# A change to a kernel

A Trainium2 kernel in Tile for eight cores. Each change is traced through the code before it is run; then its result is given, and at the end why.

## The inputs

From the reference program:

~~~python
D_MODEL = 2048
BATCH = 1
SEQ = 256
DEPTH = 2
PLE_DIM = 256
EPS = 1e-6
QBLK = 128
NEG_INF = -1e30
BIG = 1e6
NSA_HEADS = 8
NSA_KV = 2
NSA_GROUP = NSA_HEADS // NSA_KV
NSA_HD = 128
CMP_STRIDE = 16
CMP_LEN = 2 * CMP_STRIDE
SEL_LEN = 64
SEL_TOPK = 16
WIN = 512
N_BRANCH = 3
DIFF_HEADS = 8
DIFF_QK = 64
DIFF_V = 2 * DIFF_QK
A_Q = NSA_HEADS * NSA_HD
A_KV = NSA_KV * NSA_HD
A_GATE = NSA_HEADS * N_BRANCH
B_QK = DIFF_HEADS * 2 * DIFF_QK
B_V = DIFF_HEADS * DIFF_V
ATTN_IN = A_Q + 6 * A_KV + A_GATE + 2 * B_QK + B_V
MIX_OUT = A_Q + B_V
LRU_W = D_MODEL
LRU_BLOCKS = 8
LRU_BW = LRU_W // LRU_BLOCKS
CONV_W = 4
LRU_C = 8.0
D_FF = -(-8 * D_MODEL // (3 * 256)) * 256
N_ATTN = (DEPTH + 1) // 2
N_REC = DEPTH // 2
kernel_name = "hybrid_nsa_diff_rglru_trunk"
~~~

The reference program's inputs, by name, type and shape, before any split over the cores:

~~~text
x: bfloat16 [1, 256, 2048]
p: bfloat16 [2, 1, 256, 256]
g_mix: bfloat16 [2, 2048]
g_ffn: bfloat16 [2, 2048]
g_ple: bfloat16 [2, 2048]
g_final: bfloat16 [2048]
w_in_attn: bfloat16 [1, 2048, 5656]
cmp_pe_k: bfloat16 [1, 32, 128]
cmp_w1_k: bfloat16 [1, 32, 128, 128]
cmp_w2_k: bfloat16 [1, 128, 128]
cmp_pe_v: bfloat16 [1, 32, 128]
cmp_w1_v: bfloat16 [1, 32, 128, 128]
cmp_w2_v: bfloat16 [1, 128, 128]
diff_lq1: bfloat16 [1, 64]
diff_lk1: bfloat16 [1, 64]
diff_lq2: bfloat16 [1, 64]
diff_lk2: bfloat16 [1, 64]
diff_subln: bfloat16 [1, 8, 128]
w_out_attn: bfloat16 [1, 2048, 2048]
w_in_rec: bfloat16 [1, 2048, 4096]
conv_w: bfloat16 [1, 4, 2048]
conv_b: bfloat16 [1, 2048]
lru_wa: bfloat16 [1, 8, 256, 256]
lru_ba: bfloat16 [1, 2048]
lru_wx: bfloat16 [1, 8, 256, 256]
lru_bx: bfloat16 [1, 2048]
lru_lambda: bfloat16 [1, 2048]
w_out_rec: bfloat16 [1, 2048, 2048]
w_ffn_gate: bfloat16 [2, 2048, 5632]
w_ffn_up: bfloat16 [2, 2048, 5632]
w_ffn_down: bfloat16 [2, 5632, 2048]
w_ple_proj: bfloat16 [2, 256, 2048]
w_ple_gate: bfloat16 [2, 2048, 2048]
~~~

## The kernel

This version passes the check below. Parts that the changes do not touch are left out, as marked.

~~~python
import contextlib
import concourse.bass as bass
from concourse import mybir
A8 = ("core_a", "core_b", "hbm")
BF = mybir.dt.bfloat16
HF = mybir.dt.float16
F32 = mybir.dt.float32
I32 = mybir.dt.int32
ACT = mybir.ActivationFunctionType
ALU = mybir.AluOpType
AX = mybir.AxisListType
RG = [list(range(8))]
EPS = 1e-6
NEG = -1e30
def input_shard_spec():
    return {
        "p": (None, None, None, None),
        "g_ffn": (None, A8),
        "g_ple": (None, A8),
        "g_final": (A8,),
        "cmp_pe_k": (None, A8, None),
        "cmp_w1_k": (None, A8, None, None),
# ... lines 23 to 40 left out
def kernel(tc, ins, outs):
    nc = tc.nc
    V, S, PE, GP, SY = nc.vector, nc.scalar, nc.tensor, nc.gpsimd, nc.sync
    es = contextlib.ExitStack()
    with es:
        cst = es.enter_context(tc.sbuf_pool(name="cst", bufs=1))
        wk = es.enter_context(tc.sbuf_pool(name="wk", bufs=2))
        wk1 = es.enter_context(tc.sbuf_pool(name="wk1", bufs=1))
# ... lines 49 to 51 left out
        def acc():
            return pacc.tile([128, 4, 128], F32, name="acc")
        smp = psm.tile([128, 2, 128], F32, name="small")
        def small():
            return smp[:, 0, :]
        def trp(n, dt=BF):
            return ptr.tile([128, 8, 128], dt, name="trp" if dt == BF else "trh", tag="trp")
# ... lines 59 to 61 left out
        identf = cst.tile([128, 128], F32, name="identf")
# ... lines 63 to 65 left out
        ident = cst.tile([128, 128], BF, name="ident")
        V.tensor_copy(ident[:], identf[:])
        identh = cst.tile([128, 128], HF, name="identh")
        V.tensor_copy(identh[:], identf[:])
        onesf = cst.tile([128, 128], F32, name="onesf")
        V.memset(onesf[:], 1.0)
        onec = cst.tile([128, 1], BF, name="onec")
        V.memset(onec[:], 1.0 / 2048.0)
        cmask = cst.tile([128, 128], BF, name="cmask")
# ... lines 75 to 77 left out
        kneg = cst.tile([128, 2, 15], BF, name="kneg")
        kval = cst.tile([128, 2, 15], F32, name="kval")
# ... lines 80 to 85 left out
        SYNC = mybir.DependencyInfo(mybir.DependencyClass.Sync, mybir.DependencyReason.DATA)
        def ld(out, in_, ahead=2, after=None):
            d = SY.dma_start(out=out, in_=in_)
            if len(issued) >= ahead:
                tc.add_manual_dep(d.ins, issued[-ahead], SYNC, reason="pace")
            if after is not None:
                tc.add_manual_dep(d.ins, after.ins.name, SYNC, reason="pace")
            issued.append(d.ins.name)
        def kview(ap):
            return ap.rearrange("(k p) f -> p k f", p=128)
        xN = cst.tile([128, 2, 2048], BF, name="xN", tag="xN")
        xv = ins["x"][0].rearrange("(h p) d -> p h d", p=128)
        win = kview(ins["w_in_attn"][0])
        gm = cst.tile([16, 128], BF, name="gm")
        S.dma_start(out=gm[:], in_=ins["g_mix"][0].rearrange("(j p) -> j p", p=128))
        wkvg = cst.tile([128, 16, 256], BF, name="wkvg", tag="wkvg")
        st = cst.tile([64, 128], BF, name="st")
        GP.memset(st[:], 0.0)
        lq = cst.tile([128, 4, 64], BF, name="lq")
        xs = cst.tile([128, 2, 256], BF, name="xs")
        wqq = cst.tile([128, 4, 16, 128], BF, name="wqq", tag="wqq")
        w1 = cst.tile([128, 2, 4, 128], BF, name="w1")
        w2 = cst.tile([128, 2, 128], BF, name="w2")
        wo = [cst.tile([128, 16, 256], BF, name="wo0", tag="wo"), None]
        CW = (256, 448)
        wgu = [cst.tile([128, 16, 2, CW[c]], BF, name=f"wgu{c}") for c in range(2)]
        wd = [cst.tile([128, 6, 512], BF, name=f"wd{b}") for b in range(4)]
        wgt = cst.tile([128, 16, 2, 64], BF, name="wgt")
        wpg = [None, None]
        wpp = [cst.tile([128, 2, 256], BF, name="wpp0"), None]
        wax = cst.tile([128, 2, 2, 256], BF, name="wax")
        pN = cst.tile([128, 2, 2, 256], BF, name="pN")
# ... lines 118 to 121 left out
        def stage_rows(r0, n, src, eng):
            eng.dma_start(out=st[r0:r0 + n, :], in_=src)
        OFF = (2584, 3608, 4632, 0)
        def load_q(i, b, after=None, ahead=2):
            ld(wqq[:, i, 8 * b:8 * b + 8], win[:, 8 * b:8 * b + 8, bass.ds(pid_s * 128 + OFF[i], 128)], ahead, after)
# ... lines 127 to 146 left out
        def load_gu(i, c):
            n = 8 - 4 * c
            return [(wgu[c][:, n * b:n * b + n, g, :], kview(ins[nm][i])[:, n * b:n * b + n, 256 * c:256 * c + CW[c]])
                    for b in range(2 + 2 * c) for g, nm in enumerate(("w_ffn_gate", "w_ffn_up"))]
        def load_dn(i):
            dn = ins["w_ffn_down"][i]
            out = [(wd[b][:, 0:5, :], dn[0:640, 512 * b:512 * b + 512].rearrange("(k p) f -> p k f", p=128)) for b in range(4)]
            return out + [(wd[b][64:128, 5, :], dn[640:704, 512 * b:512 * b + 512]) for b in range(4)]
        def load_ple(i):
            wpg[i] = cst.tile([128, 16, 256], BF, name=f"wpg{i}", tag="wpg")
            return [
                (wpg[i][:, 8 * b:8 * b + 8], kview(ins["w_ple_gate"][i])[:, 8 * b:8 * b + 8]) for b in range(2)]
        def load_wo(i):
            if i:
                wo[1] = cst.tile([128, 16, 256], BF, name="wo1", tag="wo")
                wpp[1] = cst.tile([128, 2, 256], BF, name="wpp1", tag="sel1")
                pend.append((wpp[1][:], kview(ins["w_ple_proj"][1])))
            src = kview(ins["w_out_rec" if i else "w_out_attn"][0])
            return [(wo[i][:, 8 * b:8 * b + 8], src[:, 8 * b:8 * b + 8]) for b in ((0, 1) if i else (1, 0))]
        class Ev:
            def __init__(self):
                self.t = None
            def set(self):
                self.t = D.t
        class Driver:
            def __init__(self, start):
                self.free = {e: start for e in ("PE", "V", "A", "Q", "D")}
                self.res = {"acc": 5, "trp": 2, "small": 1}
                self.threads, self.n, self.t, self.now = [], 0, start, 0.0
                self.loaded = 75.0
            def spawn(self, gen, pri, t=None):
                self.n += 1
                th = {"r": self.t if t is None else t, "p": pri, "n": self.n, "g": gen, "q": None, "l": 0.2}
                self.threads.append(th)
                self.fetch(th)
            def fetch(self, th):
                self.t = th["r"]
                try:
                    th["q"] = next(th["g"])
                except StopIteration:
                    self.threads.remove(th)
            def start_of(self, th):
                q = th["q"]
                if isinstance(q, tuple):
                    return max(th["r"] + (th["l"] if q[0] != "PE" else 0.0), self.free.get(q[0], 0.0))
                if isinstance(q, str):
                    return max(th["r"], self.now) if self.res[q] else None
                if isinstance(q, float):
                    return max(th["r"], q)
                q = q if isinstance(q, list) else [q]
                if any(e.t is None for e in q):
                    return None
                return max([th["r"]] + [e.t for e in q])
            def step(self):
                best = None
                for th in self.threads:
                    t = self.start_of(th)
                    if t is not None and (best is None or (t, th["p"], th["n"]) < best[0]):
                        best = ((t, th["p"], th["n"]), th)
                if best is None:
# ... lines 207 to 211 left out
                if isinstance(q, tuple):
                    if q[0] == "PE" and t - self.free["PE"] > 0.4:
                        for _ in range(int((t - self.free["PE"]) * WARM / 0.09)):
                            PE.matmul(smp[:, 1, :], ident[:], ident[:], start=True, stop=True)
# ... lines 216 to 221 left out
            def run(self):
                while self.threads:
                    self.step()
        WARM = 0.5
        D = Driver(13.0)
        def free(res):
            D.res[res] += 1
        def v(n):
            return ("V", (64 + n) / 960)
        def a(n):
            return ("A", 0.19 + n / 1200)
        def mms(ops, step=8, cost=0.064):
            for i in range(0, len(ops), step):
                part = ops[i:i + step]
                yield ("PE", cost * len(part))
                for o, l, r, st_, sp in part:
                    PE.matmul(o, l, r, start=st_, stop=sp)
# ... lines 239 to 254 left out
        def newton(x, h, key):
            y = wk1.tile([128, 1], F32, name=f"nw_y{key}{h}")
            q = wk1.tile([128, 1], F32, name=f"nw_q{key}{h}")
            yield v(1)
            V.tensor_scalar(out=y[:].bitcast(I32), in0=x.bitcast(I32), scalar1=-0.5, scalar2=1597463007.0, op0=ALU.mult, op1=ALU.add)
            for c in (-3.0, -12.0):
                yield v(64)
                V.scalar_tensor_tensor(out=q[:], in0=y[:], scalar=y[:, 0:1], in1=x, op0=ALU.mult, op1=ALU.mult)
                yield v(1)
                V.scalar_tensor_tensor(out=y[:], in0=q[:], scalar=c, in1=y[:], op0=ALU.add, op1=ALU.mult)
            return y
        def newton_now(x):
            y = None
            g = newton(x, 0, "x")
            try:
                while True:
                    next(g)
            except StopIteration as e:
                y = e.value
            return y
        gmp = trp(1)
        PE.transpose(gmp[:, 0, 0:16], gm[:], ident[0:16, 0:16])
        gmc = cst.tile([128, 16], F32, name="gmc")
        V.tensor_copy(gmc[:], gmp[:, 0, 0:16])
        jk = cst.tile([128, 2, 2048], HF, name="jk", tag="wpg")
        ssx = cst.tile([128, 2], F32, name="ssx")
        X1 = [cst.tile([128, 16, 128], HF, name=f"X1{h}", tag=f"X1{h}") for h in range(2)]
        for h in range(2):
            S.activation(jk[:, h, :], xN[:, h, :], ACT.Square, accum_out=ssx[:, h:h + 1])
        def x_norm(h):
            vx = wk.tile([128, 1], F32, name="vx")
            V.tensor_scalar(out=vx[:], in0=ssx[:, h:h + 1], scalar1=1.0 / 2048, scalar2=EPS, op0=ALU.mult, op1=ALU.add)
            y = newton_now(vx[:])
            for b in range(2):
                c = slice(1024 * b, 1024 * b + 1024)
                V.tensor_scalar(out=jk[:, h, c], in0=xN[:, h, c], scalar1=y[:, 0:1], scalar2=0.0625, op0=ALU.mult, op1=ALU.mult)
        def x_trans(h):
            tps = [trp(8, HF) for b in range(2)]
            for b in range(2):
                for k in range(8):
                    kk = b * 8 + k
                    PE.transpose(tps[b][:, k, :], jk[:, h, kk * 128:(kk + 1) * 128], identh[:])
            V.tensor_tensor(out=X1[h][:, 0:8, :], in0=tps[0][:],
                            in1=gmc[:, 0:8].unsqueeze(2).broadcast_to([128, 8, 128]), op=ALU.mult)
            for k in range(3, 8):
                S.activation(X1[h][:, 8 + k, :], tps[1][:, k, :], ACT.Copy, scale=gmc[:, 8 + k:9 + k])
            V.tensor_tensor(out=X1[h][:, 8:11, :], in0=tps[1][:, 0:3, :],
                            in1=gmc[:, 8:11].unsqueeze(2).broadcast_to([128, 3, 128]), op=ALU.mult)
# ... lines 303 to 306 left out
        H = [cst.tile([128, 2, 128], F32, name=f"H{h}") for h in range(2)]
        G = [[cst.tile([128, 8, 256], BF, name=f"G{h}{i}") for i in range(2)] for h in range(2)]
        KV = [cst.tile([128, 8, 195], HF, name=f"KV{h}") for h in range(2)]
        ZR = cst.tile([128, 8, 60], F32, name="ZR")
        SS = [[cst.tile([128, 8, 1], F32, name=f"SS{h}{i}") for i in range(6)] for h in range(2)]
        gi = [1, 1]
        def nextbuf(h):
            gi[h] ^= 1
            return G[h][gi[h]]
# ... lines 316 to 319 left out
        dq = [cst.tile([128, 128], HF, name=f"dq{h}") for h in range(2)]
        qa = [cst.tile([128, 128], HF, name=f"qa{h}") for h in range(2)]
        dk = cst.tile([128, 2, 128], HF, name="dk")
        dv = cst.tile([128, 2, 128], HF, name="dv")
        OS = [cst.tile([128, 2, 128], BF, name=f"OS{h}") for h in range(2)]
        rawT = cst.tile([128, 4, 272], HF, name="rawT")
        sel = [cst.tile([128, 4, 128], HF, name=f"sel{h}") for h in range(2)]
        KT = cst.tile([128, 2, 2, 128], HF, name="KT")
        gg = [cst.tile([128, 3], F32, name=f"gg{h}") for h in range(2)]
        vc = cst.tile([128, 128], HF, name="vc")
        Pc = cst.tile([128, 2, 128], HF, name="Pc")
        HID = [cst.tile([128, 6, 128], BF, name=f"HID{h}") for h in range(2)]
        xsel = cst.tile([128, 2, 2, 15, 4], HF, name="xsel")
        zs = cst.tile([128, 60], F32, name="zs")
        kcT = cst.tile([128, 15], HF, name="kcT")
        col = cst.tile([128, 64], F32, name="col")
        subl = cst.tile([128, 1], F32, name="subl")
        lm = cst.tile([128, 8], F32, name="lm")
# ... lines 338 to 342 left out
        E = {}
        R = {}
        def ev(*key):
            if key not in E:
                E[key] = Ev()
            return E[key]
        kcp = []
        def st_kv():
            for h in range(2):
# ... lines 352 to 356 left out
                kvs = wk1.tile([128, 195], HF, name=f"kvs{h}")
# ... lines 358 to 360 left out
                E[("kv", h)] = yield from gather(KV[h][:], kvs[:], 195)
                ev("kvsent", h).set()
        def st_small():
            yield 15.0
# ... lines 365 to 370 left out
            free("trp")
            ev("col").set()
            V.tensor_scalar(out=subl[:], in0=col[:, 44:45], scalar1=0.05, scalar2=None, op0=ALU.mult)
            for i in range(2):
                yield ("V", 0.3)
                lj = wk1.tile([128, 64], F32, name="lj")
# ... lines 377 to 382 left out
            V.tensor_scalar(out=lm[:, 5:6], in0=lm[:, 4:5], scalar1=-0.2, scalar2=None, op0=ALU.add)
            ev("lam").set()
        QT = {0: 13.9, 1: 18.6, 3: 22.0, 2: 25.4}
        def st_proj():
            for i in (0, 1, 3, 2):
# ... lines 388 to 390 left out
                for h in range(2):
                    if i == 0 and h == 1:
                        yield 14.3
                    ops = []
# ... lines 395 to 397 left out
                    yield from mms(ops, 8, 0.068)
                    D.spawn(st_projout(i, h, ps), 1)
        def st_projout(i, h, ps):
            yield 0.0
# ... lines 402 to 413 left out
            if h == 1:
                free("acc")
                if i == 2:
                    load_rec()
            ev("q", i, h).set()
        def st_prep(h):
            yield ev("kvsent", h)
# ... lines 421 to 429 left out
            free("trp")
            ev("raw", h).set()
            yield v(128)
            V.tensor_copy(sel[h][:], kvf[:, 512:1536].rearrange("p (u x) -> p u x", u=4)[:, :, bass.ds(grp_v * 128, 128)])
            yield v(3)
            gt = wk1.tile([128, 3], F32, name=f"gt{h}")
# ... lines 436 to 445 left out
            free("trp")
            ev("KT", h).set()
            yield v(3)
            V.tensor_scalar(out=gg[h][:], in0=gt[:], scalar1=0.5, scalar2=0.5, op0=ALU.mult, op1=ALU.add)
            ev("gg", h).set()
        def st_cmp():
            yield [ev("raw", 0), ev("raw", 1), ev("col")]
# ... lines 453 to 467 left out
            z = cst.tile([128, 2, 15], F32, name="z")
            zt = cst.tile([128, 2, 15], F32, name="zt")
# ... lines 470 to 481 left out
            gz = cst.tile([128, 2, 15], HF, name="gz")
# ... lines 483 to 490 left out
            V.tensor_scalar(out=kcT[:], in0=ps[:, 0, 0:15], scalar1=0.5, scalar2=None, op0=ALU.mult)
            ev("kcT").set()
            yield v(128)
            V.tensor_scalar(out=vc[0:15, :], in0=ps[0:15, 1, :], scalar1=0.5, scalar2=None, op0=ALU.mult)
            free("acc")
            ev("vc").set()
        def scores(h, c, lhs, rhs, P, mx, sm, done):
            yield "acc"
            ps = acc()
# ... lines 500 to 509 left out
            free("acc")
            done.set()
        def st_diff(h):
            nk = 128 * (h + 1)
            mx = wk1.tile([128, 2], F32, name=f"mxd{h}")
            sm = wk1.tile([128, 2], F32, name=f"smd{h}")
            P = wk1.tile([128, 2, 128 * (h + 1)], HF, name=f"Pd{h}", tag=f"gs{h}")
            yield [ev("q", 0, h)] + [ev("q", 1, kt) for kt in range(h + 1)]
            done = [Ev(), Ev()]
            for c in range(2):
                D.spawn(scores(h, c, lambda c: dq[h][64 * c:64 * c + 64, :], lambda c, kt: dk[64 * c:64 * c + 64, kt, :],
                               P, mx, sm, done[c]), 1 + h)
            yield done + [ev("lam")]
            rc = wk1.tile([128, 2], F32, name=f"rcd{h}")
            yield v(2)
# ... lines 525 to 537 left out
            PT = wk1.tile([128, 2, 128], HF, name=f"PTd{h}", tag=f"dg{h}")
# ... lines 539 to 545 left out
            oj = wk1.tile([128, 128], F32, name=f"oj{h}", tag=f"ts{h}")
            so = wk1.tile([128, 1], F32, name=f"so{h}")
# ... lines 548 to 552 left out
            ob = wk1.tile([128, 128], BF, name=f"ob{h}")
# ... lines 554 to 563 left out
            E[("od", h)] = yield from gather(G[h][1][:, :, 128:256], OS[h][:, 1, :], 128)
            ev("odsent", h).set()
        def st_nsa(h):
            nk = 128 * (h + 1)
            mx = wk1.tile([128, 3], F32, name=f"mxn{h}")
            sm = wk1.tile([128, 3], F32, name=f"smn{h}")
            P = wk1.tile([128, 2, 128 * (h + 1)], HF, name=f"Pn{h}", tag=f"th{h}")
            yield [ev("q", 3, h)] + [ev("KT", kt) for kt in range(h + 1)]
            done = [Ev(), Ev()]
            for c in range(2):
                D.spawn(scores(h, c, lambda c: qa[h][:], lambda c, kt: KT[:, c, kt, :], P, mx, sm, done[c]), 2 + h)
            yield done + [ev("gg", h)]
            rc = wk1.tile([128, 3], F32, name=f"rcn{h}")
            yield v(2)
# ... lines 578 to 591 left out
            PT = wk1.tile([128, 5, 128], HF, name=f"PTn{h}")
# ... lines 593 to 603 left out
            sc = wk1.tile([128, 15], F32, name=f"sc{h}")
# ... lines 605 to 607 left out
            yield a(15)
            S.activation(sc[:], sc[:], ACT.Exp, accum_out=sm[:, 2:3])
            yield v(1)
            V.reciprocal(rc[:, 2:3], sm[:, 2:3])
            yield v(1)
            V.tensor_tensor(out=rc[:, 2:3], in0=rc[:, 2:3], in1=gg[h][:, 0:1], op=ALU.mult)
            yield v(70)
            V.scalar_tensor_tensor(out=Pc[:, h, 0:15], in0=sc[:], scalar=rc[:, 2:3], in1=kval[:, h, :], op0=ALU.mult, op1=ALU.mult)
            yield "trp"
            yield ("PE", 0.12)
            tp = trp(1, HF)
            PE.transpose(tp[:, 0, :], Pc[:, h, :], identh[:])
            yield v(64)
            V.tensor_copy(PT[:, n, :], tp[:, 0, :])
            free("trp")
            yield ev("vc")
            yield "acc"
            yield ("PE", 0.11 * (n + 1))
            ps = acc()
            m = 0
            for c in range(2):
                for kt in range(h + 1):
                    PE.matmul(ps[:, 0, :], sel[kt][:, 2 * c + 1, :], PT[:, m, :], start=(m == 0), stop=False)
                    m += 1
            PE.matmul(ps[:, 0, :], vc[:], PT[:, n, :], start=False, stop=True)
            yield a(128)
            S.copy(OS[h][:, 0, :], ps[:, 0, :])
            free("acc")
            E[("on", h)] = yield from gather(G[h][1][:, :, 0:128], OS[h][:, 0, :], 128)
            ev("onsent", h).set()
        D.free["PE"] = 11.5
        D.spawn(st_kv(), 0, 11.0)
        while len(kcp) < 2:
            D.step()
        load_q(1, 1, after=kcp[0], ahead=99)
        load_q(3, 0, after=kcp[1], ahead=99)
        load_q(3, 1, ahead=99)
        load_q(2, 0, ahead=99)
        load_q(2, 1, ahead=99)
        SY.dma_start(out=xs[:], in_=xv[:, :, bass.ds(pid_s * 256, 256)])
        for o, i_ in load_wo(0) + load_gu(0, 0) + load_gu(0, 1):
            ld(o, i_)
        SY.dma_start(out=pN[:], in_=ins["p"][:, 0].rearrange("i (h p) d -> p i h d", p=128))
        SY.dma_start(out=wpp[0][:], in_=kview(ins["w_ple_proj"][0]))
        for n_, (o, i_) in enumerate(load_dn(0)):
            if n_ < 4:
                ld(o, i_)
            else:
                SY.dma_start(out=o, in_=i_)
        for o, i_ in load_ple(0):
            ld(o, i_)
        def load_rec():
            wir_ = cst.tile([128, 16, 2, 256], BF, name="wir", tag="wqq")
            R["wir"] = wir_
            wrv = kview(ins["w_in_rec"][0])
            for g in range(2):
                for b in range(2):
                    ld(wir_[:, 8 * b:8 * b + 8, g, :], wrv[:, 8 * b:8 * b + 8, bass.ds(pid_s * 256 + 2048 * g, 256)])
            SY.dma_start(out=wax[:, 0], in_=kview(ins["lru_wa"][0, 0]))
            SY.dma_start(out=wax[:, 1], in_=kview(ins["lru_wx"][0, 0]))
        D.spawn(st_proj(), 3)
        D.spawn(st_small(), 2)
        for h in range(2):
            D.spawn(st_prep(h), 0)
            D.spawn(st_diff(h), 1 + h)
            D.spawn(st_nsa(h), 2 + h)
        D.spawn(st_cmp(), 1)
        pend = []
        def pump(n, after):
            for _ in range(min(n, len(pend))):
                o, i_ = pend.pop(0)
                D.loaded = max(D.loaded, D.t) + 1.0
                ld(o, i_, 3 if o.shape[0] == 128 else 99, after)
        pT = {}
        PP = [[cst.tile([128, 2, 128], BF, name=f"PP{i}{h}") for h in range(2)] for i in range(2)]
        lt = cst.tile([128, 12], F32, name="lt")
        hb = cst.tile([128, 4], F32, name="hb")
        ssi = [0, 0]
        PUMP = [0, 0, 13, 0, 10, 14, 12, 99, 0, 0]
        counts = {}
        def halved(part):
            return [(o[:, q], i_[:, q]) for o, i_ in part
                    for q in ((slice(0, o.shape[1] // 2), slice(o.shape[1] // 2, o.shape[1])) if len(o.shape) > 2 and o.shape[1] > 2 else (slice(None),))]
        def once_both(key, fn):
            counts[key] = counts.get(key, 0) + 1
            if counts[key] == 2:
                fn()
        def run_now(gen):
            for _ in gen:
                pass
        def publish(h, gcol, pub, pri, final=False, pre=None):
            buf = nextbuf(h)
            pub["buf"] = buf
            hg = wk1.tile([128, 2, 128], BF, name=f"hg{h}")
            for j in range(2):
                yield from pre(j)
                if j == 1:
                    D.spawn(norm(h, pub, final), pri)
                yield v(128)
                V.tensor_scalar(out=hg[:, j, :], in0=H[h][:, j, :], scalar1=col[:, gcol + j:gcol + j + 1], scalar2=None, op0=ALU.mult)
                if final:
                    if j == 0:
                        hn = wk1.tile([128, 2, 128], BF, name=f"hn{h}", tag=f"us{h}")
                    yield "trp"
                    yield ("PE", 0.11)
                    tp = trp(1)
                    PE.transpose(tp[:, 0, :], hg[:, j, :], ident[:])
                    yield v(128)
                    V.tensor_copy(hn[:, j, :], tp[:, 0, :])
                    free("trp")
                    if j == 1:
                        yield pub["sse"]
                    e = yield from gather(buf[:, :, j * 128:(j + 1) * 128], hn[:, j, :], 128)
                else:
                    e = yield from gather(buf[:, :, j * 128:(j + 1) * 128], hg[:, j, :], 128)
                pub[j].t = e.t
        def add_acc(h, j, ps, last):
            yield v(128)
            V.tensor_tensor(out=H[h][:, j, :], in0=H[h][:, j, :], in1=ps, op=ALU.add)
            if last:
                free("acc")
        def norm(h, pub, final):
            sq = wk1.tile([128, 2, 128], BF, name=f"sq{h}")
            yield a(256)
            S.activation(sq[:], H[h][:], ACT.Square)
            yield "small"
            yield ("PE", 0.06)
            ps = small()
            for j in range(2):
                PE.matmul(ps[:, 0:1], sq[:, j, :], onec[:], start=(j == 0), stop=(j == 1))
            ssend = wk1.tile([128, 1], F32, name=f"ssend{h}")
            yield v(1)
            fed = V.tensor_scalar(out=ssend[:], in0=ps[:, 0:1], scalar1=EPS / 8, scalar2=None, op0=ALU.add)
            free("small")
            sb = SS[h][ssi[h]]
            ssi[h] += 1
            e = yield from gather(sb[:], ssend[:], 2)
            pub["sse"].set()
            if not final:
                pump(PUMP.pop(0), fed)
            yield e
            vx = wk1.tile([128, 1], F32, name=f"vx{h}")
            yield v(8)
            V.reduce_sum(vx[:], sb[:].rearrange("p r o -> p (r o)"), axis=AX.X)
            y = yield from newton(vx[:], h, "n")
            if final:
                pub["y"] = y
            else:
                dg = wk1.tile([128, 128], F32, name=f"dg{h}")
                yield v(128)
                V.tensor_scalar(out=dg[:], in0=identf[:], scalar1=y[:, 0:1], scalar2=0.0625, op0=ALU.mult, op1=ALU.mult)
                yield "small"
                yield ("PE", 0.25)
                ps = small()
                PE.matmul(ps, onesf[:], dg[:], start=True, stop=True)
                rb = wk1.tile([128, 128], F32, name=f"rb{h}")
                yield v(128)
                V.tensor_copy(rb[:], ps)
                free("small")
                pub["rb"] = rb
            pub["rbe"].set()
        def newpub():
            return {0: Ev(), 1: Ev(), "rbe": Ev(), "sse": Ev()}
        def out_proj0(h, pub, pri):
            yield ev("odsent", h)
            yield E[("od", h)]
            yield "acc"
            ps = acc()
            for jj in (1, 0):
                yield ev("odsent" if jj else "onsent", h)
                yield E[("od" if jj else "on", h)]
                for j in range(2):
                    yield from mms([(ps[:, j, :], wo[0][:, jj * 8 + r, j * 128:(j + 1) * 128],
                                     G[h][1][:, r, jj * 128:(jj + 1) * 128], r == 0 and jj == 1 and j == 0, r == 7 and jj == 0 and j == 1)
                                    for r in range(8)])
            once_both("wo", lambda: pend.extend(halved(load_wo(1))))
            yield from publish(h, 18, pub, pri, pre=lambda j: add_acc(h, j, ps[:, j, :], j == 1))
        def dense(pub, ps, ws):
            buf = pub["buf"]
            for j in range(2):
                yield pub[j]
                for q, w in enumerate(ws):
                    yield from mms([(ps[:, q, :], w(2 * r + j), buf[:, r, j * 128:(j + 1) * 128], j == 0 and r == 0 and q == 0,
                                     j == 1 and r == 7 and q == len(ws) - 1) for r in range(8)])
        def gu(t, g):
            if t is None:
                return lambda k: wgt[:, k].rearrange("p g f -> p (g f)")
            if t < 2:
                return lambda k: wgu[0][:, k, g, t * 128:t * 128 + 128]
            return lambda k: wgu[1][:, k, g, t * 128 - 256:t * 128 - 128]
        def act_pair(h, t0, ps, pub, done):
            yield pub["rbe"]
            rb = pub["rb"]
            rbb = rb[:].unsqueeze(1).broadcast_to([128, 2, 128])
            gs = wk1.tile([128, 2, 128], F32, name=f"gs{h}")
            th = wk1.tile([128, 2, 128], F32, name=f"th{h}")
            us = wk1.tile([128, 2, 128], BF, name=f"us{h}")
            sl = wk1.tile([128, 2, 128], BF, name=f"sl{h}")
            yield v(256)
            V.tensor_tensor(out=gs[:], in0=ps[:, 0:2, :], in1=rbb, op=ALU.mult)
            yield v(256)
            V.scalar_tensor_tensor(out=us[:], in0=ps[:, 2:4, :], scalar=0.5, in1=rbb, op0=ALU.mult, op1=ALU.mult)
            free("acc")
            yield a(256)
            S.activation(th[:], gs[:], ACT.Tanh, scale=0.5)
            yield v(256)
            V.scalar_tensor_tensor(out=sl[:], in0=th[:], scalar=1.0, in1=gs[:], op0=ALU.add, op1=ALU.mult)
            yield v(128)
            V.tensor_tensor(out=HID[h][:, t0:t0 + 2, :], in0=us[:], in1=sl[:], op=ALU.mult)
            done.set()
        def act_4a(h, pa, pub, done):
            yield pub["rbe"]
            rb = pub["rb"]
            gs = wk1.tile([128, 128], F32, name=f"gs4{h}")
            th = wk1.tile([128, 128], F32, name=f"th4{h}")
            sl = wk1.tile([128, 128], BF, name=f"sl4{h}")
            ts = wk1.tile([128, 128], F32, name=f"ts{h}")
            tl = wk1.tile([128, 128], F32, name=f"tl{h}")
            yield v(128)
            V.tensor_tensor(out=ts[:], in0=pa[:, 1, :], in1=rb[:], op=ALU.mult)
            yield v(128)
            V.tensor_tensor(out=gs[:], in0=pa[:, 0, :], in1=rb[:], op=ALU.mult)
            free("acc")
            yield a(128)
            S.activation(tl[0:64, :], ts[0:64, :], ACT.Tanh, scale=0.5)
            yield a(128)
            S.activation(th[:], gs[:], ACT.Tanh, scale=0.5)
            yield v(128)
            V.scalar_tensor_tensor(out=ts[0:64, :], in0=tl[0:64, :], scalar=1.0, in1=ts[0:64, :], op0=ALU.add, op1=ALU.mult)
            yield v(128)
            V.scalar_tensor_tensor(out=sl[:], in0=th[:], scalar=1.0, in1=gs[:], op0=ALU.add, op1=ALU.mult)
            yield a(128)
            S.activation(tl[64:128, :], ts[0:64, :], ACT.Copy, scale=0.5)
            yield v(128)
            V.tensor_tensor(out=HID[h][64:128, 5, :], in0=ts[64:128, :], in1=tl[64:128, :], op=ALU.mult)
            pub["sl4"] = sl
            done.set()
        def act_4b(h, pb, pub, dep, done):
            yield [dep, pub["rbe"]]
            us = wk1.tile([128, 128], BF, name=f"us4{h}")
            yield v(128)
            V.scalar_tensor_tensor(out=us[:], in0=pb[:, 0, :], scalar=0.5, in1=pub["rb"][:], op0=ALU.mult, op1=ALU.mult)
            free("acc")
            yield v(96)
            V.tensor_tensor(out=HID[h][:, 4, :], in0=us[:], in1=pub["sl4"][:], op=ALU.mult)
            done.set()
        evs = []
        def evac(dst, src, b, done):
            if b in (1, 2):
                yield a(512)
                evs.append(S.copy(dst, src))
            else:
                yield v(512)
                evs.append(V.tensor_copy(dst, src))
            free("acc")
            done.set()
        def ffn(h, i, pub, pri, nxt):
            yield pub[0]
            done = [Ev() for _ in range(4)]
            for g0 in range(2):
                if i == 0:
                    yield [43.0, 53.6][g0]
                yield "acc"
                ps = acc()
                yield from dense(pub, ps, [gu(2 * g0 + t, g) for t, g in ((0, 0), (1, 0), (0, 1), (1, 1))])
                D.spawn(act_pair(h, 2 * g0, ps, pub, done[g0]), pri - 1)
                if i == 0 and g0 == 0:
                    once_both("gu0", lambda: pend.extend(halved(load_gu(1, 0))))
            assert i == 0 or len(pend) <= 16
            if h == 0:
                yield v(1100)
                V.tensor_copy(wgt[:], wgu[1][:, :, :, 384:448])
            yield "acc"
            pa = acc()
            yield from dense(pub, pa, [gu(4, 0), gu(None, None)])
            D.spawn(act_4a(h, pa, pub, done[2]), pri - 1)
            yield "acc"
            pb = acc()
            yield from dense(pub, pb, [gu(4, 1)])
            D.spawn(act_4b(h, pb, pub, done[2], done[3]), pri - 1)
            if i == 0:
                once_both("gu1", lambda: pend.extend(halved(load_gu(1, 1))))
            yield done[:2]
            assert i == 0 or len(pend) <= 4
            snd = cst.tile([128, 2, 8, 128], BF, name="snd", tag=f"X1{h}")
            ab = nextbuf(h)
            got = []
            for j in range(2):
                sent = [Ev(), Ev()]
                for b in range(2):
                    yield "acc"
                    ps = acc()
                    if i == 0 and j == 0:
                        yield 63.0
                    for ks in ((0, 1, 2, 3), (5, 4)):
                        ops = []
                        for m in range(4):
                            c0 = (2 * (4 * b + m) + j) * 128
                            ops += [(ps[:, m, :], wd[c0 // 512][:, k, c0 % 512:c0 % 512 + 128], HID[h][:, k, :],
                                     k == 0 and m == 0, k == 4 and m == 3) for k in ks]
                        if ks[0]:
                            yield done
                        yield from mms(ops)
                    D.spawn(evac(snd[:, j, 4 * b:4 * b + 4, :].rearrange("p s f -> p (s f)"),
                                 ps[:].rearrange("p a b -> p (a b)"), 2 * j + b, sent[b]), 0)
                if j == 0:
                    D.spawn(sender(h, ab, snd, j, sent, got), 0)
                else:
                    if i == 0:
                        once_both("dn", lambda: pend.extend(halved(load_dn(1))))
                    yield sent
                    e = yield from gather(ab[:, :, 128:256], snd[:, 1], 128, True)
                    got.append(e)
            def summed(j):
                yield got[j]
                yield "acc"
                ps = acc()
                yield from mms([(ps[:, 0, :], ident[:], ab[:, r, j * 128:(j + 1) * 128], r == 0, r == 7) for r in range(8)])
                yield from add_acc(h, j, ps[:, 0, :], True)
            pub = newpub()
            yield from publish(h, 22 + 2 * i, pub, h, pre=summed)
            yield pub[0]
            yield "acc"
            ps = acc()
            ww = wpg[i]
            yield from dense(pub, ps, [(lambda j: lambda k: ww[:, k, j * 128:(j + 1) * 128])(j) for j in range(2)])
            if i == 0:
                once_both("ple", load_ple1)
            yield pub["rbe"]
            zz = wk1.tile([128, 2, 128], F32, name=f"zz{h}", tag=f"gs{h}")
            yield v(256)
            V.tensor_tensor(out=zz[:], in0=ps[:, 0:2, :], in1=pub["rb"][:].unsqueeze(1).broadcast_to([128, 2, 128]), op=ALU.mult)
            free("acc")
            yield a(256)
            S.activation(zz[:], zz[:], ACT.Tanh, scale=0.5)
            yield ev("PP", i, h)
            yield v(256)
            V.scalar_tensor_tensor(out=zz[:], in0=zz[:], scalar=1.0, in1=PP[i][h][:], op0=ALU.add, op1=ALU.mult)
            def gated(j):
                yield v(128)
                V.tensor_tensor(out=H[h][:, j, :], in0=H[h][:, j, :], in1=zz[:, j, :], op=ALU.add)
            nxt.append(gated)
        def sender(h, ab, snd, j, sent, got):
            yield sent
            e = yield from gather(ab[:, :, 0:128], snd[:, 0], 128, True)
            got.append(e)
        def load_ple1():
            pend.extend(halved(load_ple(1)))
        def ple_proj(i):
            if i == 0:
                yield 57.0
            else:
                yield [ev("PP", 0, 1), ev("xb", 0)]
            if i == 0:
                for l in range(2):
                    yield "trp"
                    yield ("PE", 0.4)
                    tp = trp(4)
                    for h in range(2):
                        for d in range(2):
                            PE.transpose(tp[:, d * 2 + h, :], pN[:, l, h, d * 128:(d + 1) * 128], ident[:])
                    pT[l] = cst.tile([128, 2, 2, 128], BF, name=f"pT{l}")
                    yield v(512)
                    V.tensor_copy(pT[l][:].rearrange("p d h t -> p (d h) t"), tp[:, 0:4, :])
                    free("trp")
                dcv = cst.tile([128, 8, 128], HF, name="dcv", tag="pN")
                R["dcv"] = dcv
                for q in range(8):
                    yield ("Q", 0.35)
                    GP.tensor_scalar(out=dcv[:, q, :], in0=identh[:], scalar1=col[:, 28 + q:29 + q], scalar2=None, op0=ALU.mult)
            for h in range(2):
                yield "acc"
                ps = acc()
                yield from mms([(ps[:, j, :], wpp[i][:, d, j * 128:(j + 1) * 128], pT[i][:, d, h, :], d == 0, d == 1)
                                for j in range(2) for d in range(2)])
                yield a(256)
                S.activation(PP[i][h][:], ps[:, 0:2, :], ACT.Copy, scale=0.5)
                free("acc")
                ev("PP", i, h).set()
        def rec_consts():
            yield [ev("col"), ev("kcT")]
            yield 48.0
            yield ("V", 0.1)
            R["xb"] = cst.tile([128, 2, 260], HF, name="xb", tag="rawT")
            R["hs"] = cst.tile([128, 2, 256], F32, name="hs", tag="w1")
            V.memset(R["xb"][:, :, 0:3], 0.0)
            yield a(2)
            S.activation(lt[:, 0:2], col[:, 42:44], ACT.Abs)
            yield a(2)
            S.activation(lt[:, 2:4], lt[:, 0:2], ACT.Exp, scale=-1.0)
            yield v(2)
            V.tensor_scalar(out=lt[:, 2:4], in0=lt[:, 2:4], scalar1=1.0, scalar2=None, op0=ALU.add)
            yield ("A", 2.8)
            S.activation(lt[:, 4:6], lt[:, 2:4], ACT.Ln)
            S.activation(lt[:, 0:2], lt[:, 2:4], ACT.Exp)
            yield v(2)
            V.tensor_scalar(out=lt[:, 6:8], in0=col[:, 42:44], scalar1=-1.0, scalar2=0.0, op0=ALU.mult, op1=ALU.max)
            yield v(2)
            V.tensor_tensor(out=lt[:, 4:6], in0=lt[:, 4:6], in1=lt[:, 6:8], op=ALU.add)
            yield v(2)
            V.tensor_scalar(out=lt[:, 8:10], in0=lt[:, 4:6], scalar1=-4.0, scalar2=None, op0=ALU.mult)
            yield v(2)
            V.tensor_scalar(out=lt[:, 10:12], in0=lt[:, 4:6], scalar1=4.0, scalar2=None, op0=ALU.mult)
            yield v(2)
            V.tensor_scalar(out=hb[:], in0=col[:, 38:42], scalar1=0.5, scalar2=None, op0=ALU.mult)
        def rec(h, pub):
            wir = R["wir"]
            xb, hs = R["xb"], R["hs"]
            t0 = 128 * h
            blk = lambda g, j: (lambda k: wir[:, k, g, j * 128:(j + 1) * 128])
            yield pub[0]
            yield "acc"
            px = acc()
            yield from dense(pub, px, [blk(0, j) for j in range(2)])
            gdone = Ev()
            D.spawn(gelu(h, pub, blk, gdone), h)
            yield pub["rbe"]
            rbb = pub["rb"][:].unsqueeze(1).broadcast_to([128, 2, 128])
            yield v(256)
            V.tensor_tensor(out=xb[:, :, 3 + t0:131 + t0], in0=px[:, 0:2, :], in1=rbb, op=ALU.mult)
            free("acc")
            ev("xb", h).set()
            tmp = cst.tile([128, 5, 2, 128], F32, name="tmp", tag="xN" if h == 0 else "wkvg")
            xc, aa, a2 = (tmp[:, i] for i in range(3))
            th = tmp[:, 3:5].rearrange("p a b c -> p (a b) c")
            xcb = wk1.tile([128, 2, 128], BF, name=f"xcb{h}")
            if h == 1:
                yield ev("xb", 0)
            yield "acc"
            pc = acc()
            dcv = R["dcv"]
            for j in range(2):
                yield from mms([(pc[:, j, :], dcv[:, 2 * w + j, :], xb[:, j, t0 + w:t0 + w + 128], w == 0, w == 3) for w in range(4)])
            for j in range(2):
                yield a(128)
                S.activation(xcb[:, j, :], pc[:, j, :], ACT.Identity, bias=col[:, 36 + j:37 + j])
            D.spawn(conv_out(xc, pc), 6)
            yield "acc"
            gp = acc()
            yield from mms([(gp[:, 2 * w + j, :], wax[:, w, d, j * 128:(j + 1) * 128], xcb[:, d, :], d == 0, d == 1)
                            for w in range(2) for j in range(2) for d in range(2)])
            for q in range(2):
                yield a(128)
                S.activation(th[:, q, :], gp[:, q, :], ACT.Tanh, scale=0.5, bias=hb[:, q:q + 1])
            for j in range(2):
                yield a(128)
                S.activation(aa[:, j, :], th[:, j, :], ACT.Exp, scale=lt[:, 8 + j:9 + j], bias=lt[:, 8 + j:9 + j])
                yield a(128)
                S.activation(th[:, j, :], th[:, j, :], ACT.Tanh, scale=lt[:, 10 + j:11 + j], bias=lt[:, 10 + j:11 + j])
            for q in range(2, 4):
                yield a(128)
                S.activation(th[:, q, :], gp[:, q, :], ACT.Tanh, scale=0.5, bias=hb[:, q:q + 1])
            free("acc")
            yield v(256)
            V.tensor_tensor(out=a2, in0=aa, in1=aa, op=ALU.mult)
            yield v(256)
            V.scalar_tensor_tensor(out=a2, in0=a2, scalar=1.0, in1=th[:, 0:2, :], op0=ALU.add, op1=ALU.mult)
            yield v(256)
            V.scalar_tensor_tensor(out=xc, in0=th[:, 2:4, :], scalar=1.0, in1=xc, op0=ALU.add, op1=ALU.mult)
            yield gdone
            yield ("A", 2.7)
            S.activation(a2, a2, ACT.Sqrt, scale=0.25)
            yield v(256)
            V.tensor_tensor(out=xc, in0=xc, in1=a2, op=ALU.mult)
            ro = wk1.tile([128, 2, 128], BF, name=f"ro{h}", tag=f"sl{h}")
# ... lines 1073 to 1076 left out
            for j in range(2):
                init = 0.0 if h == 0 else hs[:, j, t0 - 1:t0]
                yield v(240)
                V.tensor_tensor_scan(hs[:, j, t0:t0 + 128], aa[:, j, :], xc[:, j, :], init, ALU.mult, ALU.add)
                yield v(128)
                fed = V.scalar_tensor_tensor(out=ro[:, j, :], in0=hs[:, j, t0:t0 + 128], scalar=0.5, in1=R[("yb", h)][:, j, :], op0=ALU.mult, op1=ALU.mult)
                e = yield from gather(buf[:, :, j * 128:(j + 1) * 128], ro[:, j, :], 128)
                es_.append(e)
            ev("hs", h).set()
            return buf, es_
        def conv_out(xc, pc):
            for j in range(2):
                yield v(128)
                V.tensor_scalar(out=xc[:, j, :], in0=pc[:, j, :], scalar1=col[:, 36 + j:37 + j], scalar2=None, op0=ALU.add)
            free("acc")
        def gelu(h, pub, blk, done):
            yield "acc"
            py = acc()
            yield from dense(pub, py, [blk(1, j) for j in range(2)])
            yield pub["rbe"]
            yb = wk1.tile([128, 2, 128], F32, name=f"yb{h}", tag=f"th{h}")
            gl = wk1.tile([128, 2, 128], F32, name=f"gl{h}", tag=f"gs{h}")
# ... lines 1099 to 1111 left out
            R[("yb", h)] = yb
            done.set()
        def out_proj1(h, buf, es_, pub, pri):
            yield es_[0]
            yield "acc"
            ps = acc()
            for jj in range(2):
                yield es_[jj]
                for j in range(2):
                    yield from mms([(ps[:, j, :], wo[1][:, 2 * r + jj, j * 128:(j + 1) * 128],
                                     buf[:, r, jj * 128:(jj + 1) * 128], r == 0 and jj == 0 and j == 0, r == 7 and jj == 1 and j == 1)
                                    for r in range(8)])
            yield from publish(h, 20, pub, pri, pre=lambda j: add_acc(h, j, ps[:, j, :], j == 1))
        def main(h):
            yield 27.0
# ... lines 1127 to 1137 left out
            nxt = []
            D.spawn(wrap(ffn(h, 0, pub, 6 + h, nxt), e), 6 + h)
            yield e
            pub = newpub()
# ... lines 1142 to 1146 left out
            nxt = []
            D.spawn(wrap(ffn(h, 1, pub, 6 + h, nxt), e), 6 + h)
            yield e
            pub = newpub()
            yield from publish(h, 26, pub, h, True, pre=nxt[0])
            yield [pub[0], pub[1], pub["rbe"]]
            fo = cst.tile([128, 2048], BF, name="fo", tag=f"X1{h}")
            src = pub["buf"][:].rearrange("p r f -> p (r f)")
# ... lines 1155 to 1159 left out
        def wrap(gen, e):
            yield from gen
            e.set()
        D.spawn(rec_consts(), 9)
        D.spawn(ple_proj(0), 2)
        D.spawn(ple_proj(1), 2)
        for h in range(2):
            D.spawn(main(h), h)
        D.run()
~~~

## The check

Each version is built for the chip and then run in the instruction-level simulator with its race detector on. The run must end, and the outputs must be finite and agree with the reference within bounds. A version can fail by a data race, a semaphore race, a deadlock, NaN or inf, wrong values, a read of memory that it has not written, or a refusal by the build. The simulator fills memory that was never written with NaN and refuses most reads of bytes that still belong to an earlier tile. Tile gives a tile its slot at its first write; tiles of one tag take their slots in the order in which the code first writes them, while other ready work may be reordered; a deadlock over slots is found when the kernel is built.

## Change 1, to the kernel above

~~~diff
--- before.py
+++ after.py
@@ -861,10 +861,20 @@
                 evs.append(V.tensor_copy(dst, src))
             free("acc")
             done.set()
+        def tails(i, tdone):
+            if i == 0:
+                yield 53.4
+            yield ("V", 0.65)
+            assert i == 0 or len(pend) <= 16
+            V.tensor_copy(wgt[:], wgu[1][:, :, :, 384:448])
+            tdone.set()
         def ffn(h, i, pub, pri, nxt):
             yield pub[0]
             done = [Ev() for _ in range(4)]
+            tdone = ev("tail", i)
             for g0 in range(2):
+                if h == 0 and g0 == i:
+                    D.spawn(tails(i, tdone), -1)
                 if i == 0:
                     yield [43.0, 53.6][g0]
                 yield "acc"
@@ -873,10 +883,7 @@
                 D.spawn(act_pair(h, 2 * g0, ps, pub, done[g0]), pri - 1)
                 if i == 0 and g0 == 0:
                     once_both("gu0", lambda: pend.extend(halved(load_gu(1, 0))))
-            assert i == 0 or len(pend) <= 16
-            if h == 0:
-                yield v(1100)
-                V.tensor_copy(wgt[:], wgu[1][:, :, :, 384:448])
+            yield tdone
             yield "acc"
             pa = acc()
             yield from dense(pub, pa, [gu(4, 0), gu(None, None)])
~~~

### Trace

1. Hunk by hunk.
 - Hunk 1a adds generator `tails(i, tdone)`. It optionally yields the time 53.4, then `("V", 0.65)`, asserts on `pend`, copies `wgu[1][:, :, :, 384:448]` into `wgt`, and sets an event.
 - Hunk 1b adds `tdone = ev("tail", i)`, and a spawn by h == 0 at pass g0 == i, with priority -1.
 - Hunk 2 drops the inline assert, the `v(1100)` yield and the copy, and puts `yield tdone` in their place for both h.
 - No tile, tag, PSUM bank or shape is added.

2. Names and driver types. `ev`, `pend`, `wgt` and `wgu` are kernel locals defined earlier. `53.4` is a float, which `start_of` maps to `max(th["r"], q)`. `("V", 0.65)` is a tuple on the known key "V". `tdone` is an `Ev`, wrapped by `q if isinstance(q, list) else [q]`. The key `("tail", i)` meets no other printed key. Part of `step` is left out. Spawning inside a running generator already happens with `act_pair`. `fetch` sets `self.t = th["r"]`, and the new thread got `r = self.t`, so `D.t` is unchanged.

3. Operand legality. The copy is the same VectorE instruction as before: SBUF bf16 to SBUF bf16, [128, 16, 2, 64] on both sides. `wgu[1]` is [128, 16, 2, 448], so 384:448 ends exactly at its edge.

4. Does `wgt` hold data before its first read, for both halves? The read is `gu(None, None)` in the `pa` dense. Each h passes `yield tdone` first, and `start_of` returns None while `e.t is None`. `tdone.set()` runs after `V.tensor_copy(wgt[:], ...)` has been traced. So the copy precedes both `pa` readers in program order, and Tile draws the read-after-write edge. In the old text only h == 0 traced the copy and h == 1 relied on driver times, so this order is firmer now.

5. Layer 0 source bytes. `wgu[1]` is filled by `load_gu(0, 1)` in `for o, i_ in load_wo(0) + load_gu(0, 0) + load_gu(0, 1)`. That is traced before the `main` threads are spawned, so the copy at 53.4 follows it and waits for its DMAs. All of k is covered: n = 8 - 4 = 4, b = 0..3, giving 16 slots, each for gate and up, 448 columns wide. Late DMAs would only stall the VectorE queue. Those DMAs depend on earlier DMAs, not on later VectorE work, so no cycle forms.

6. Overwriting `wgu[1]` for layer 1. `load_gu(1, 1)` enters `pend` at the second `once_both("gu1", ...)`, after each half traced `pa` and `pb`, which follow `yield tdone`. The layer 0 copy is therefore traced before the reload, and the write-after-read edge protects it.

7. Layer 1 source bytes: can the earlier copy be traced before the reload?
 - The items, in push order, are wo 1 + 4 = 5, gu0 4 × 2 = 8, gu1 8 × 2 = 16, dn 4 × 2 + 4 = 12, ple 2 × 2 = 4, a total of 45.
 - `PUMP` is 13 at its third entry (wo and gu0), then 0, 10 and 14. Sums after the pops are 0, 0, 13, 13, 23, 37, 49.
 - gu1 occupies positions 14 to 29, so it is wholly issued once 37 is reached, leaving 8. The bound 16 is exactly dn 12 + ple 4.

8. Which pops precede the copy? `tails(1)` is spawned in `ffn(0, 1)` at g0 == 1, after the g0 == 0 dense has been traced. That dense waits on `pub[0]` and `pub[1]`, the gathers of the publish in front of it. That publish spawned its norm at j == 1, and the norm reaches `pump(PUMP.pop(0), fed)` after three short yields while the gather is still in flight. Half 0 contributes four pops by then (out_proj0, layer 0 ffn output, the publish into rec, out_proj1). Half 1's first two make six, which is sum 37. Some of `main` is left out, so half 1's lag is not printed. However, the unmoved g0 == 1 dense reads `wgu[1][:, k, g, 0:256]` from the same stage, so it too needs the reload traced by about then. The assert stays in front of the copy, so a reload still queued ahead of dn and ple would stop the build rather than pass stale data.

9. Rewriting `wgt` for layer 1 while layer 0 readers remain? gu1 was pushed only when both halves had traced `pa` of layer 0, and its items are issued before this copy. Both layer 0 reads are therefore earlier in program order, and the write waits for them. Layer 1 readers wait on `ev("tail", 1)`, a different event from `ev("tail", 0)`, so half 1 cannot slip through on the layer 0 set.

10. Can the driver stick on `yield tdone`?
 - `tails` takes no "acc", "trp" or "small", so nothing can starve it.
 - A waiting ffn holds no unassigned bank: both g0 accumulators were handed to `act_pair`, which frees them after `rbe`. `rbe` needs "small", not "acc".
 - If half 1 reaches layer 1 first, it waits for half 0 to get to g0 == 1. Half 0 needs only "acc" entries that other threads return.
 - For i == 0 the spawn is at g0 == 0, and for i == 1 at g0 == 1. Both passes always run, once each, for h == 0.

11. Slots under the shifted schedule. VectorE is now charged 0.65 instead of (64 + 1100)/960 = 1.21, so later threads may be traced in a slightly different order. The single-slot tiles are `gs{h}`, `th{h}`, `us{h}` and `sl{h}`, written by two `act_pair` threads per half. Both can wait on the same `rbe`. Does an interleaving cross? The earlier thread has the earlier ready time and number, so each tag keeps the order pair 0, pair 1. Pair 0's readers never need a pair 1 tile, so slots drain. `act_4a` uses its own `gs4`, `th4`, `sl4`, `ts` and `tl`. Accumulators stay counted by `res["acc"]`.

12. Neighbours on VectorE. The copy at 53.4 sits just before the g0 == 1 matmuls at 53.6. Both only read `wgu[1]`, in disjoint columns. The Trainium skill's SBUF page says engines contend there only at the VectorE and GpSimd shared port, where one blocks. The GpSimd `dcv` work can be delayed but not corrupted. No PSUM bank is touched by the copy.

13. Weighing. No fault was followed to a failure. The riskiest new access is the layer 1 copy of `wgu[1]`, now traced one dense group earlier. It is closed by the pump sums and by `assert i == 0 or len(pend) <= 16` directly before it. The new `wgt` order is closed by `yield tdone`. The remaining doubt is the unprinted part of `main` and a build effect of the shifted order. The forecast is that the version passes.

Verdict before the run: it passes the check (chance of passing: 89 in 100).

### Result

The version deadlocked.

~~~text
concourse.bass_interp.DeadlockException: Deadlock detected!
Tile gs0_2473 (needed by I-2488, InstTensorTensor from kernel.py::807) is waiting for a slot of tag 'gs0' (without tag= or offset=, a tile's tag is its name) of pool 'wk1' (bufs=1); all of that tag's slots are held by gs0_2407.
If the tiles on a line above must be live at the same time, raise bufs= for their tag or give some of them another tag.
Core 0, ins I-2497, InstTensorScalarPtr from kernel.py::1087 deadlocked waiting for instruction I-2488, InstTensorTensor from kernel.py::807 to start in instruction I-2497
Core 0, ins I-2506, InstTensorScalarPtr from kernel.py::814 deadlocked waiting for instruction I-2497, InstTensorScalarPtr from kernel.py::1087 to start in instruction I-2506
Core 0, ins I-2507, InstTensorScalarPtr from kernel.py::1089 deadlocked waiting for instruction I-2497, InstTensorScalarPtr from kernel.py::1087 to complete in instruction I-2507
Core 0, ins I-2507, InstTensorScalarPtr from kernel.py::1089 deadlocked waiting for instruction I-2506, InstTensorScalarPtr from kernel.py::814 to start in instruction I-2507
Core 0, ins I-2516, InstTensorTensor from kernel.py::816 deadlocked waiting for instruction I-2506, InstTensorScalarPtr from kernel.py::814 to complete in instruction I-2516
Core 0, ins I-2516, InstTensorTensor from kernel.py::816 deadlocked waiting for instruction I-2507, InstTensorScalarPtr from kernel.py::1089 to start in instruction I-2516
Core 0, ins I-2517, InstRemoteDMABroadcastHostgenTriggerAnt from kernel.py::248 deadlocked waiting for instruction I-2507, InstTensorScalarPtr from kernel.py::1089 to complete in instruction I-2517
Core 0, ins I-2518, InstRemoteWaitInc from kernel.py::249 deadlocked waiting for instruction I-2517, InstRemoteDMABroadcastHostgenTriggerAnt from kernel.py::248 to complete in instruction I-2518
[cut]
~~~

## Trying a fix

Line 807 is the `gs` product in `act_pair`, for `gs0`, and the slot belongs to the half's other pair. VectorE's printed order is I-2488 (807), I-2497 (1087, the scan in `rec`), I-2506 (814), I-2507 (1089), I-2516 (816). Line 809 lies between one pair's 807 and its 814 but is absent there, so I-2506 is pair 0's `sl`, which reads `gs0_2407`. Pair 1 writes `gs` first and waits for a reader queued behind it. Step 11's ready-time argument fails: ScalarE work, likely half 1's `rec` with its 2.7 charge, can delay pair 0's `th`. Moving the copy into `tails`, charged `("V", 0.65)`, likely shifted this. The message is cut. A repair can order the pairs; waiting for `done[0]` covers `gs`, `th`, `us` and `sl` without new SBUF.

~~~diff
--- before.py
+++ after.py
@@ -796,6 +796,6 @@
                 return lambda k: wgu[0][:, k, g, t * 128:t * 128 + 128]
             return lambda k: wgu[1][:, k, g, t * 128 - 256:t * 128 - 128]
-        def act_pair(h, t0, ps, pub, done):
-            yield pub["rbe"]
+        def act_pair(h, t0, ps, pub, dep, done):
+            yield dep + [pub["rbe"]]
             rb = pub["rb"]
             rbb = rb[:].unsqueeze(1).broadcast_to([128, 2, 128])
@@ -881,5 +881,5 @@
                 ps = acc()
                 yield from dense(pub, ps, [gu(2 * g0 + t, g) for t, g in ((0, 0), (1, 0), (0, 1), (1, 1))])
-                D.spawn(act_pair(h, 2 * g0, ps, pub, done[g0]), pri - 1)
+                D.spawn(act_pair(h, 2 * g0, ps, pub, done[:g0], done[g0]), pri - 1)
                 if i == 0 and g0 == 0:
                     once_both("gu0", lambda: pend.extend(halved(load_gu(1, 0))))
~~~

Pair 0 gets `[pub["rbe"]]`, while pair 1 also waits for `done[0]`, set after pair 0's last read is traced. No pair 1 write to the four shared tags can then precede a pair 0 reader. Pair 0 needs no further "acc" entry, so the wait cannot close a driver cycle. Pair 1 keeps its accumulator longer, which shifts later threads. The `pend` asserts or another single-slot tag could show a second fault, but the order is now explicit and passing is likely. Chance of passing: 82 in 100.

The patched version passed the check.

The run confirms that making pair 1 wait for `done[0]` removes the deadlock, and that the `pend` asserts hold under the new order. It does not show what delayed pair 0; `rec`'s ScalarE work stays a likely cause. The patch cures the fault and keeps `tails`. It gives up queueing pair 1's first products before pair 0 is traced to its end. The patched version was not run on a chip.

## Why change 1 failed

The deciding rule is the one-slot rule of `wk1` with `bufs=1`, joined to VectorE issue in traced order, which `tc.manual_schedule()` fixes in this kernel: a slot is freed only after its tile's last access, here a read, and under that fixed order the reader cannot start before a write queued ahead of it. In the passing kernel no event ordered the two pairs; only the driver's modelled times kept their chains apart.

On a chip. The build stops while the instructions are being ordered, so no program exists and nothing reaches a chip.

The trace in hindsight. Step 11 went wrong. It asked the right question and closed it with "The earlier thread has the earlier ready time and number, so each tag keeps the order pair 0, pair 1. Pair 0's readers never need a pair 1 tile, so slots drain." A reader need not use a pair 1 tile to be blocked: it is enough that pair 1's write stands ahead of it on the same queue. Ready time and thread number order only the operations competing at that moment, and pair 0 is not competing for VectorE while its `Tanh` is pending.

The printed `act_pair` showed the exposure: the only event it waited for was `pub["rbe"]`, and it yields to ScalarE between the `gs` write and the `sl` read.

Step 12 considered only the layer 0 copy at 53.4, not the layer 1 copy, whose new place also shifts the driver's order. The counts in steps 7 and 8 (45 items, 37 after six pops) recount correctly. Step 8's "three short yields" before the pump is a miscount: `norm` prints four yields before `fed`, one of them for "small", and then enters `gather`. The deadlock does not turn on it.

To carry over. When a change shifts work in a time-driven trace whose engine order `tc.manual_schedule()` fixes, check the threads that share a one-slot tag: neither the last use of the first thread's tile nor anything that use waits for may be queued behind the second thread's first write. An event or the order of the code can ensure this; earlier ready times alone do not.
